# A change to a kernel

A Trainium2 kernel in Tile. Each change is traced through the code before it is run; then its result is given, and at the end why.

## The inputs

From the reference program:

~~~python
D_MODEL = 1024
BATCH = 1
SEQ = 1024
DEPTH = 1
D_MIX = D_MODEL
D_SSM = D_MIX // 2
D_ATTN = D_MIX // 2
SSM_GROUP_CH = 16
SSM_GROUPS = D_SSM // SSM_GROUP_CH
SSM_STATE = 64
HEAD_DIM = 64
N_HEADS = D_ATTN // HEAD_DIM
KV_HEADS = 2
Q_PER_KV = N_HEADS // KV_HEADS
WINDOW = 128
BLOCK = 128
D_PLE = 256
EPS = 1e-6
SPLIT_SIZES = (D_SSM, D_SSM, N_HEADS * HEAD_DIM, KV_HEADS * HEAD_DIM, KV_HEADS * HEAD_DIM, D_ATTN)
SPLIT_IDX = tuple(int(s) for s in np.cumsum(SPLIT_SIZES)[:-1])
D_IN = sum(SPLIT_SIZES)
kernel_name = "hymba_s5_swa_sink_alibi_layer"
_first_inputs = setup_inputs
_narrow_inputs = setup_inputs
~~~

The reference program's inputs, by name, type and shape:

~~~text
x: float32 [1, 1024, 1024]
p: float32 [1, 1, 1024, 256]
pre_norm_g: float32 [1, 1024]
w_in: float32 [1, 1024, 2304]
ssm_lam_re: float32 [1, 32, 64]
ssm_lam_im: float32 [1, 32, 64]
ssm_log_step: float32 [1, 32]
ssm_b_re: float32 [1, 32, 64, 16]
ssm_b_im: float32 [1, 32, 64, 16]
ssm_c_re: float32 [1, 32, 16, 64]
ssm_c_im: float32 [1, 32, 16, 64]
ssm_d: float32 [1, 512]
ssm_w_glu: float32 [1, 512, 512]
ssm_b_glu: float32 [1, 512]
attn_sinks: float32 [1, 8]
w_out: float32 [1, 1024, 1024]
post_norm_g: float32 [1, 1024]
pl_w_proj: float32 [1, 256, 1024]
pl_w_gate: float32 [1, 1024, 1024]
pl_b_gate: float32 [1, 1024]
~~~

## The kernel

This version passes the check below. Parts that the changes do not touch are left out, as marked.

~~~python
import math
from contextlib import ExitStack
from functools import partial
import numpy as np
import concourse.bass as bass
import concourse.tile as tile
from concourse import mybir
from concourse.masks import make_identity
F32 = mybir.dt.float32
F32R = mybir.dt.float32r
I32 = mybir.dt.int32
AF = mybir.ActivationFunctionType
ALU = mybir.AluOpType
AX = mybir.AxisListType
PSUM = bass.MemoryType.PSUM
DRAM = bass.MemoryType.DRAM
P = 128
D = 1024
T = 1024
KT = D // P
HALF = 512
G = 32
N = 64
PC = 16
CH = 8
NC = T // CH
EPS = 1e-6
HEADS = 8
NB = T // P
AHEAD = 20
BUFS = dict(t4=4, w_st=2, w_hi=4, w_lo=4, ta=2, mt=1, m=1, w=2, sw=2, qt=2, tz=2, co=2, si=2, u=2, e0=2, e1=1,
            coef=2, t7=2, stat=12, ps_mm=4, ps_tab=2, ps_w=1, ps_y=1)
MAGIC = 1.5 * 2.0**23
TWO_PI = 2.0 * math.pi
def _split_const(value, bits):
    m, e = math.frexp(value)
    return math.ldexp(math.floor(math.ldexp(m, bits)), e - bits)
PI_1 = _split_const(TWO_PI, 9)
PI_2 = _split_const(TWO_PI - PI_1, 11)
PI_3 = TWO_PI - PI_1 - PI_2
LN2_1 = _split_const(math.log(2.0), 11)
LN2_2 = math.log(2.0) - LN2_1
def layer_kernel(
    tc, x_in, xT, xS, pT, w_in, w_glu, w_out, w_gate, w_proj, vecs, sinks,
    lam_re, lam_im, log_step, bc, ssm_d, out,
):
    nc = tc.nc
    V, S, Q, PE = nc.vector, nc.scalar, nc.gpsimd, nc.tensor
    with ExitStack() as top:
        cp = top.enter_context(tc.tile_pool(name="const", bufs=1))
        mp = top.enter_context(tc.tile_pool(name="main", bufs=1))
        pp = top.enter_context(tc.tile_pool(name="psum", bufs=4, space=PSUM))
        dp = top.enter_context(tc.tile_pool(name="scratch", bufs=1, space=DRAM))
        w_in012 = [mp.tile([P, KT, P], F32, name="w_in012", tag="t4", bufs=BUFS["t4"]) for _ in range(3)]
        vec = cp.tile([P, 28], F32, name="vec")
        nc.scalar.dma_start(out=vec, in_=vecs)
        for i in range(3):
            nc.scalar.dma_start(out=w_in012[i][:, 0], in_=w_in[i][:, 0])
        ident = cp.tile([P, P], F32, name="ident")
        make_identity(nc, ident)
        g_pre, g_post = vec[:, 0:8], vec[:, 8:16]
        hb_gate = cp.tile([P, 8], F32, name="hb_gate")
        hb_glu = cp.tile([P, 4], F32, name="hb_glu")
        def t16(shape, dt, name):
            return mp.tile(shape, dt, name=name, tag="t16", bufs=7)
        def t4(shape, dt, name):
            return mp.tile(shape, dt, name=name, tag="t4", bufs=BUFS["t4"])
        def t2(shape, dt, name, tag):
            return mp.tile(shape, dt, name=name, tag=tag, bufs=BUFS[tag])
        def bank(tag, shape=(P, 512)):
            return pp.tile(list(shape), F32, name="ps_" + tag, tag=tag, bufs=BUFS["ps_" + tag])
        def split_to(hi, lo, t):
            S.activation(hi, t, AF.Copy)
            V.tensor_tensor(out=lo, in0=t, in1=hi.bitcast(F32), op=ALU.subtract)
        def load_part(hi, lo, src, ks, st=None):
            if st is None:
                st = t2([P, ks.stop - ks.start, P], F32, "w_st", "w_st")
            i = nc.sync.dma_start(out=st, in_=src[:, ks])
            split_to(hi, lo, st)
            return i
        w_last = []
        def load_split(src, kt):
            w = []
            for k in range(0, kt, 4):
                n = min(4, kt - k)
                hi = t2([P, n, P], F32R, "w_hi", "w_hi")
                lo = t2([P, n, P], F32R, "w_lo", "w_lo")
                w_last[:] = [load_part(hi, lo, src, slice(k, k + n))]
                w.append((hi, lo))
            return w
        def products(ps, w, act, ks, first=True, last=True):
            ah, al = act
            for n, (kw, ka) in enumerate(ks):
                wh, wl = (t[:, kw % 4, :] for t in w[kw // 4])
                f, l = first and n == 0, last and n == len(ks) - 1
                for h, o in enumerate(ps):
                    yield PE.matmul(o, lhsT=wh, rhs=ah(ka, h), start=f, stop=False)
                for h, o in enumerate(ps):
                    yield PE.matmul(o, lhsT=wh, rhs=al(ka, h), start=False, stop=False)
                for h, o in enumerate(ps):
                    yield PE.matmul(o, lhsT=wl, rhs=ah(ka, h), start=False, stop=l)
        def product(*args, **kw):
            for _ in products(*args, **kw):
                pass
        def by_half(tiles, n=4):
            return lambda k, h: tiles[k // n][:, k % n, h * HALF : (h + 1) * HALF]
        def over_partitions(sumsq, others):
            ps = bank("w")
            for t in range(8):
                PE.matmul(ps[:, t : t + 1], lhsT=sumsq[:, t * P : (t + 1) * P],
                          rhs=ones_col, start=True, stop=True)
                next(others, None)
            return ps[:, 0:8]
        def row_rstd(sums, name, between):
            v = cp.tile([P, 8], F32, name=name + "v")
            V.tensor_scalar(out=v, in0=sums, scalar1=1.0 / D, scalar2=EPS, op0=ALU.mult, op1=ALU.add)
            r = cp.tile([P, 8], F32, name=name + "r")
            V.tensor_scalar(out=r.bitcast(I32), in0=v.bitcast(I32), scalar1=-0.5, scalar2=float(0x5F3759DF), op0=ALU.mult, op1=ALU.add)
            V.tensor_scalar(out=v, in0=v, scalar1=-0.5, scalar2=None, op0=ALU.mult)
            e = cp.tile([P, 8], F32, name=name + "e")
            for _ in range(3):
                V.tensor_tensor(out=e, in0=r, in1=r, op=ALU.mult)
                V.tensor_tensor(out=e, in0=e, in1=v, op=ALU.mult)
                last = V.scalar_tensor_tensor(out=r, in0=e, scalar=1.5, in1=r, op0=ALU.add, op1=ALU.mult)
            if between:
                between(last)
            rb = t4([P, T], F32, name + "b")
            for h in range(2):
                pb = bank("yw"[h])
                for t in range(4):
                    PE.transpose(pb[:, t * P : (t + 1) * P],
                                 r[:, 4 * h + t : 4 * h + t + 1].broadcast_to([P, P]), ident)
                S.copy(out=rb[:, h * HALF : (h + 1) * HALF], in_=pb)
            return rb
        ones_col = cp.tile([P, 1], F32, name="ones_col")
        V.memset(ones_col, 1.0)
        S.activation(cp.tile([P, 1], F32, name="first"), ones_col, AF.Copy)
# ... lines 138 to 144 left out
        sums = cp.tile([P, 8], F32, name="sums")
        def place(k):
            return (x_st if k < 4 else x_sq)[:, k % 4, :]
        def load_x(k, t=slice(0, T)):
            st, hi, lo = place(k)[:, t], x_hi[k // 4][:, k % 4, t], x_lo[k // 4][:, k % 4, t]
            i = nc.sync.dma_start(out=st, in_=xT[k * P : (k + 1) * P, t])
            S.activation(hi, st, AF.Copy, scale=g_pre[:, k : k + 1])
            V.scalar_tensor_tensor(out=lo, in0=st, scalar=g_pre[:, k : k + 1],
                                   in1=hi.bitcast(F32), op0=ALU.mult, op1=ALU.subtract)
            return i
        def square_x(t):
            sq = place(t)
            i = nc.sync.dma_start(out=sq, in_=x_in[t * P : (t + 1) * P, :])
            S.activation(sq, sq, AF.Square, accum_out=sums[:, t : t + 1])
            return i
        u_dr = [dp.tile([P, CH, NC], F32, name=f"u_dr{c}") for c in range(4)]
        y_dr = [dp.tile([P, CH, NC], F32, name=f"y_dr{c}") for c in range(4)]
        z_dr = [dp.tile([P, CH, NC], F32, name=f"z_dr{c}") for c in range(4)]
        def by_step(t):
            return t.rearrange("p (c j) -> p c j", j=CH)
        def evac_u(c, ps):
            u_sb = t4([P, CH, NC], F32, "u_sb")
            for h, o in enumerate(ps):
                V.tensor_tensor(
                    out=u_sb[:, :, h * 64 : (h + 1) * 64].rearrange("p j c -> p c j"),
                    in0=by_step(o), in1=by_step(rstd[:, h * HALF : (h + 1) * HALF]), op=ALU.mult)
            nc.sync.dma_start(out=u_dr[c], in_=u_sb)
        def psum_pair(tag="mm"):
            return [bank(tag) for _ in range(2)]
        warm = bank("y")
        for _ in range(21):
            PE.transpose(warm[:, 0:P], ident, ident)
        w012 = []
        for i in range(2):
            w012.append([(t2([P, 4, P], F32R, "w_hi", "w_hi"), t2([P, 4, P], F32R, "w_lo", "w_lo")) for _ in range(2)])
        w2 = t16([P, 2, KT, P], F32R, "w_2")
        w012.append([(w2[:, 0, 4 * i : 4 * i + 4], w2[:, 1, 4 * i : 4 * i + 4]) for i in range(2)])
        ps012 = [psum_pair(), psum_pair(), psum_pair("tab")]
        def load_w(i, a, b):
            hi, lo = (t[:, a % 4 : a % 4 + b - a] for t in w012[i][a // 4])
            st = w_in012[i][:, a:b]
            if a:
                nc.sync.dma_start(out=st, in_=w_in[i][:, a:b])
            split_to(hi, lo, st)
        with tc.manual_schedule(engines={mybir.EngineType.Activation, mybir.EngineType.DVE}):
            load_x(0, slice(0, HALF))
            load_w(0, 0, 1)
# ... lines 192 to 204 left out
        def first_tiles(lo, hi):
            for h in range(2 if lo == 0 else 0):
                for i in range(3):
                    product([ps012[i][h]], w012[i], tuple(lambda k, _, f=f: f(k, h) for f in xact), [(0, 0)], last=False)
            for k in range(max(lo, 1), hi):
                for i in range(3):
                    product(ps012[i], w012[i], xact, [(k, k)], first=k == 0, last=k == KT - 1)
        chain, u_first = [], []
        with tc.manual_schedule(engines={mybir.EngineType.PE}):
            first_tiles(0, 4)
        def fourth_tile(ins):
            chain.append(ins)
            first_tiles(4, KT)
            with tc.high_priority():
                for ps in ps012:
                    u_sb = t4([P, CH, NC], F32, "u_sb")
                    for h, o in enumerate(ps):
                        S.copy(out=u_sb[:, :, h * 64 : (h + 1) * 64].rearrange("p j c -> p c j"), in_=by_step(o))
                    u_first.append(u_sb)
            w3.extend(load_split(w_in[3], KT))
            ps3.extend(psum_pair())
            product(ps3, w3, xact, [(k, k) for k in range(5)], last=False)
        w3, ps3 = [], []
        with tc.manual_schedule(engines={mybir.EngineType.PE}):
            with tc.high_priority():
                rstd = row_rstd(sums, "pre", fourth_tile)
            product(ps3, w3, xact, [(k, k) for k in range(5, KT)], first=False)
        with tc.high_priority():
            for c, u_sb in enumerate(u_first):
                V.tensor_tensor(out=u_sb, in0=u_sb, in1=rstd.rearrange("p (c j) -> p j c", j=CH), op=ALU.mult)
                nc.sync.dma_start(out=u_dr[c], in_=u_sb)
        def project(m):
            w = load_split(w_in[m], KT)
            ps = psum_pair()
            product(ps, w, xact, [(k, k) for k in range(KT)])
            return ps
        carved, carved_n = [], list(range(4))
        def small(shape, name):
            n = math.prod(shape[1:])
            if not carved or carved[1] + n > 512:
                carved[:] = [t2([P, 512], F32, "setup", ("co", "co", "si", "si")[carved_n.pop(0)]), 0]
            t = carved[0][:, carved[1] : carved[1] + n]
            carved[1] += n
            return t if len(shape) == 2 else t.rearrange("p (a b) -> p a b", b=shape[2])
        def kept(shape, name):
            return cp.tile(shape, F32, name=name)
        sgn = cp.tile([P, 1], F32, name="sgn")
# ... lines 252 to 257 left out
        for h in range(2):
            r = slice(64 * h, 64 * h + 64)
            nc.sync.dma_start(out=lam[r, 0, :], in_=lam_re)
            nc.sync.dma_start(out=lam[r, 1, :], in_=lam_im)
        nc.sync.dma_start(out=lst, in_=log_step.broadcast_to([P, G]))
        ddt = cp.tile([P, G], F32, name="ddt")
        nc.sync.dma_start(out=ddt, in_=ssm_d)
        setup_loads.close()
        def ts(o, i, s1, s2=None, op0=ALU.mult, op1=ALU.add):
            if s2 is None:
                V.tensor_scalar(out=o, in0=i, scalar1=s1, scalar2=None, op0=op0)
            else:
                V.tensor_scalar(out=o, in0=i, scalar1=s1, scalar2=s2, op0=op0, op1=op1)
        def tt(o, a, b, op):
            V.tensor_tensor(out=o, in0=a, in1=b, op=op)
        def stt(o, a, s, b, op0, op1):
            V.scalar_tensor_tensor(out=o, in0=a, scalar=s, in1=b, op0=op0, op1=op1)
        def exp_exact(x, n, name, minus_one=None):
# ... lines 276 to 293 left out
            return e
        step = exp_exact(lst, G, "st")
        ab = small([P, 2, G], "ab")
        tt(ab, lam, step.unsqueeze(1).broadcast_to([P, 2, G]), ALU.mult)
# ... lines 298 to 304 left out
        NA = 8
# ... lines 306 to 351 left out
        def cmul(o_re, o_im, a_re, a_im, b_re_, b_im_, shape, name):
            n = math.prod(shape[1:])
            def temp(tag):
                return t2([P, n], F32, name, tag).rearrange("p (a b) -> p a b", b=shape[2])
            t1, t2_, t3, t4_ = (temp(t) for t in ("qt", "qt", "w", "w"))
            tt(t1, a_re, b_re_, ALU.mult)
            tt(t2_, a_im, b_im_, ALU.mult)
            tt(t3, a_re, b_im_, ALU.mult)
            tt(t4_, a_im, b_re_, ALU.mult)
            tt(o_re, t1, t2_, ALU.subtract)
            tt(o_im, t3, t4_, ALU.add)
        def powers(lo, n, by):
            def b(t):
                return t[:, by : by + 1, :].broadcast_to([P, n, G])
            cmul(L_re[:, by + lo : by + lo + n, :], L_im[:, by + lo : by + lo + n, :],
                 L_re[:, lo : lo + n, :], L_im[:, lo : lo + n, :], b(L_re), b(L_im), [P, n, G], f"L{by}")
# ... lines 368 to 397 left out
        GB = 4
        WID = GB * NC
        def big(name, tag):
            return t2([P, WID], F32, name, tag)
        t7_dr = dp.tile([G // GB, GB, PC, 2 * CH, PC], F32, name="t7_dr")
# ... lines 403 to 407 left out
        last = cp.tile([P, PC], F32, name="last")
# ... lines 409 to 411 left out
        def of_in(L, c):
            return L[:, c * GB : c * GB + GB, :].unsqueeze(2).broadcast_to([P, GB, PC, CH])
        def of_out(L, c):
            return L[:, 1 : 1 + CH, c * GB : c * GB + GB].rearrange("p k g -> p g k").unsqueeze(3).broadcast_to([P, GB, CH, PC])
        def view_in(t):
            return t.rearrange("p (g q k) -> p g q k", k=CH, q=PC)
        def view_out(t):
            return t.rearrange("p (g k q) -> p g k q", k=CH, q=PC)
        def ev(t):
            return t.rearrange("p (g a b) -> p g a b", a=8, b=16)
        def per_in(b, n):
            return b["coef"][:, :, n, :].unsqueeze(3).broadcast_to([P, GB, PC, CH])
        def per_out(b, n):
            return b["coef"][:, :, n, :].unsqueeze(2).broadcast_to([P, GB, CH, PC])
        def inputs(b):
            c = b["c"]
            gs = slice(c * GB, (c + 1) * GB)
            U = b["U"] = t2([P, GB, NC], F32, "U", "u")
            nc.sync.dma_start(out=U, in_=u_dr[c // 2][(c % 2) * 64 : (c % 2) * 64 + 64].rearrange("(g q) j c -> (q j) g c", q=PC))
            coef = b["coef"] = t2([P, GB, 4, PC], F32, "coef", "coef")
            with tc.issue_after(loaded.ins):
                nc.sync.dma_start(out=coef, in_=bc[:, gs])
            t1, mt = big("t1", "ta"), big("mt", "mt")
            b["mt"] = mt
# ... lines 436 to 440 left out
            for g in range(GB):
                PE.transpose(ps[:, g * P : (g + 1) * P], mt[:, g * P : (g + 1) * P], ident)
            S.copy(out=m, in_=ps)
        def into_states(b):
# ... lines 445 to 448 left out
            for g in range(GB):
                PE.matmul(ps[:, g * NC : (g + 1) * NC], lhsT=m[:, g * P : (g + 1) * P], rhs=U[:, g, :],
                          start=True, stop=True)
            S.copy(out=w, in_=ps)
            b["w2"] = swapped(w, nc.scalar)
            ps = bank("tab")
            for g in range(GB):
                PE.matmul(ps[:, g * PC : (g + 1) * PC], lhsT=mt[:, g * P : (g + 1) * P],
                          rhs=coef[:, g, 2, :], start=True, stop=True)
            t7 = b["t7"] = t2([P, GB, PC], F32, "t7", "t7")
            tt(t7, last.unsqueeze(1).broadcast_to([P, GB, PC]),
               ddt[:, gs].unsqueeze(2).broadcast_to([P, GB, PC]), ALU.mult)
# ... lines 461 to 463 left out
            for g in range(GB):
                nc.sync.dma_start(out=bass.AP(tensor=t7_dr.tensor, offset=o + g * PC * n + n - PC, ap=[[n, PC], [-PC, CH], [1, PC]]), in_=t7[:, g, :])
            for g in range(GB):
                nc.sync.dma_start(out=tz[:, g * P : (g + 1) * P],
                                  in_=bass.AP(tensor=t7_dr.tensor, offset=o + g * PC * n + CH * PC, ap=[[n, PC], [-PC, CH], [1, P]]))
            a, qt = big("t2", "ta"), big("qt", "qt")
            tt(view_out(a), of_out(L_re, c), per_out(b, 2), ALU.mult)
            tt(view_out(qt), of_out(L_im, c), per_out(b, 3), ALU.mult)
# ... lines 472 to 476 left out
            def a_(t):
                return t[:, gs, :].unsqueeze(3).broadcast_to([P, GB, 8, 16])
            def b_(t):
                return t[:, gs, :].unsqueeze(2).broadcast_to([P, GB, 8, 16])
# ... lines 481 to 488 left out
        swaps = []
        def swapped(src, queue):
            dst = big("sw", "sw")
            queue.dma_start(out=dst[0:64], in_=src[64:128])
            swaps.append(queue.dma_start(out=dst[64:128], in_=src[0:64]))
            return dst
        def scan(b):
            w, w2, co, si, c = (b[n] for n in ("w", "w2", "co", "si", "c"))
            tt(w, w, co, ALU.mult)
            tt(w2, w2, si, ALU.mult)
            tt(w, w, w2, ALU.add)
            s = b["s"] = big("s", "w")
            for g in range(GB):
                V.tensor_tensor_scan(out=s[:, g * NC : (g + 1) * NC],
                                     data0=r8[:, c * GB + g : c * GB + g + 1].broadcast_to([P, NC]),
                                     data1=w[:, g * NC : (g + 1) * NC], initial=0.0, op0=ALU.mult, op1=ALU.add)
            b["s2"] = swapped(s, nc.sync)
        def outputs(b, behind):
            s, s2, co, si, c, U, tz, qt = (b[n] for n in ("s", "s2", "co", "si", "c", "U", "tz", "qt"))
            with ExitStack() as after:
                for i in behind:
                    after.enter_context(tc.issue_after(i.ins))
                tt(s, s, co, ALU.mult)
                tt(s2, s2, si, ALU.mult)
            tt(s, s, s2, ALU.subtract)
            y = t2([P, GB, NC], F32, "y", "sw")
            ps = bank("y")
            for g in range(GB):
                PE.matmul(ps[:, g * NC : (g + 1) * NC], lhsT=tz[:, g * P : (g + 1) * P], rhs=U[:, g, :],
                          start=True, stop=False)
                PE.matmul(ps[:, g * NC + 1 : (g + 1) * NC], lhsT=qt[:, g * P : (g + 1) * P],
                          rhs=s[:, g * NC : (g + 1) * NC - 1], start=False, stop=True)
            b["gelu"] = S.activation(y, ps.rearrange("p (g c) -> p g c", c=NC), AF.Gelu_apprx_tanh)
            for g in range(GB):
                r = (c % 2) * 64 + g * PC
                b["stored"] = nc.sync.dma_start(out=y_dr[c // 2][r : r + PC].rearrange("q i c -> i q c"), in_=y[:, g, :])
        def scaled(ps, t, scale=1.0):
            for h, o in enumerate(ps):
                hs = slice(h * HALF, (h + 1) * HALF)
                V.scalar_tensor_tensor(out=t[:, hs], in0=o, scalar=scale, in1=rstd[:, hs], op0=ALU.mult, op1=ALU.mult)
            return t
        def project_k():
            t = scaled(project(8), t4([P, T], F32, "k_f"))
            for kv in range(2):
                rows = slice(64 * kv, 64 * kv + 64)
                split_to(kk_hi[rows, kv, :], kk_lo[rows, kv, :], t[rows])
        def copy_k(kv, part):
            rows, other = slice(64 * kv, 64 * kv + 64), slice(64 - 64 * kv, 128 - 64 * kv)
            nc.sync.dma_start(out=part[other, kv, :].bitcast(F32), in_=part[rows, kv, :].bitcast(F32))
        def project_v():
            vt = scaled(project(9), t4([P, T], F32, "v_f"))
            for half in range(2):
                ps = bank("tab")
                for b in range(4):
                    PE.transpose(ps[:, b * P : (b + 1) * P], vt[:, (4 * half + b) * P : (4 * half + b + 1) * P], ident)
                S.copy(out=v_f[:, half * HALF : (half + 1) * HALF], in_=ps)
            V.tensor_tensor(out=v_step[:, P:T], in0=v_f[:, P:T], in1=v_f[:, 0 : T - P], op=ALU.subtract)
        def project_q(m):
            ps = project(14 + m)
            for h, o in enumerate(ps):
                hs = slice(h * HALF, (h + 1) * HALF)
                V.tensor_tensor(out=q_f[:, m, hs], in0=o, in1=rstd[:, hs], op=ALU.mult)
        def project_z_attn(m):
            t = scaled(project(10 + m), t4([P, T], F32, "z_half"), 0.5)
            z = z_att[:, m, :]
            S.activation(z, t, AF.Tanh)
            V.scalar_tensor_tensor(out=z, in0=z, scalar=1.0, in1=t, op0=ALU.add, op1=ALU.mult)
        def project_z_ssm(m):
            t = t4([P, CH, NC], F32, "z_half")
            for h, o in enumerate(project(4 + m)):
                hs = slice(h * HALF, (h + 1) * HALF)
                V.scalar_tensor_tensor(out=t[:, :, h * 64 : (h + 1) * 64].rearrange("p i c -> p c i"),
                                       in0=o.rearrange("p (c i) -> p c i", i=CH), scalar=0.5,
                                       in1=rstd[:, hs].rearrange("p (c i) -> p c i", i=CH), op0=ALU.mult, op1=ALU.mult)
            z = t4([P, CH, NC], F32, "z_tanh")
            S.activation(z, t, AF.Tanh)
            V.scalar_tensor_tensor(out=z, in0=z, scalar=1.0, in1=t, op0=ALU.add, op1=ALU.mult)
            nc.sync.dma_start(out=z_dr[m], in_=z)
        kk = t16([P, 2, 2, T], F32R, "kk")
        kk_hi, kk_lo = kk[:, 0], kk[:, 1]
        v_f = cp.tile([P, T], F32, name="v_f")
        v_step = cp.tile([P, T], F32, name="v_step")
# ... lines 571 to 574 left out
        k_copies = [partial(copy_k, kv, part) for kv in range(2) for part in (kk_hi, kk_lo)]
        with tc.high_priority(offset=AHEAD):
            inputs(batch[0])
            into_states(batch[0])
            phases(batch[0])
        project_k()
        tiles = ([project_v] + [partial(project_q, m) for m in range(4)] + [partial(project_z_attn, m) for m in range(4)]
                 + [partial(project_z_ssm, m) for m in range(2)])
        for c, b in enumerate(batch):
            with tc.high_priority(offset=AHEAD):
                following = batch[c + 1] if c + 1 < len(batch) else None
                if following:
# ... lines 587 to 592 left out
            for f in tiles[len(tiles) * c // len(batch) : len(tiles) * (c + 1) // len(batch)]:
                f()
                if k_copies and c > 1:
                    with tc.issue_after(w_last[0].ins):
                        k_copies.pop()()
        own = cp.tile([P, P], I32, name="own")
        Q.memset(own, 1)
        Q.affine_select(out=own, in_=own, compare_op=ALU.is_ge, fill=0, base=0, pattern=[[-1, P]], channel_multiplier=1)
        dist, near = (t2([P, P], F32, n, "coef") for n in ("dist", "near"))
        Q.iota(dist, pattern=[[-1, P]], base=P, channel_multiplier=1, allow_small_or_imprecise_dtypes=True)
        Q.iota(near, pattern=[[-1, P]], base=0, channel_multiplier=1, allow_small_or_imprecise_dtypes=True)
        V.copy_predicated(out=dist, mask=own, data=near)
        bias = [t2([P, 4, P], F32, "bias", "e0") for _ in range(2)]
        for h in range(HEADS):
            V.tensor_scalar(out=bias[h // 4][:, h % 4, :], in0=dist, scalar1=-8.0 * 2.0 ** (-(h + 1)), scalar2=None, op0=ALU.mult)
        sink = cp.tile([P, HEADS], F32, name="sink")
        nc.sync.dma_start(out=sink, in_=sinks.broadcast_to([P, HEADS]))
        V.tensor_scalar(out=sink, in0=sink, scalar1=-1.0, scalar2=None, op0=ALU.mult)
        own_t = cp.tile([P, P], F32, name="own_t")
        Q.memset(own_t, 1.0)
        Q.affine_select(out=own_t, in_=own_t, compare_op=ALU.is_ge, fill=0.0, base=0, pattern=[[1, P]], channel_multiplier=-1)
        def queries(b):
            qs = slice(b * P, (b + 1) * P)
            hi = t2([P, 4, P], F32R, "bq_hi", ("mt", "tz")[b % 2])
            lo = t2([P, 4, P], F32R, "bq_lo", ("m", "sw")[b % 2])
            split_to(hi, lo, q_f[:, :, qs])
            st = [t2([P, 4, P], F32R, "bq", t) for t in ("u", "si")]
            for kv in range(2):
                rows, other = slice(64 * kv, 64 * kv + 64), slice(64 - 64 * kv, 128 - 64 * kv)
                nc.gpsimd.dma_start(out=st[kv][rows].bitcast(F32), in_=hi[rows].bitcast(F32))
                nc.gpsimd.dma_start(out=st[kv][other].bitcast(F32), in_=lo[rows].bitcast(F32))
            return st
        def stat(name):
            return t2([P, 4], F32, name, "stat")
        class Unit:
            def __init__(self, i):
                self.b, self.half = divmod(i, 2)
                self.qs = slice(self.b * P, (self.b + 1) * P)
                self.ms = slice(2 * self.half, 2 * self.half + 2)
            def scores(self):
                b = self.b
                k0 = max(b - 1, 0) * P
                wk = b * P + P - k0
                self.sc = t2([P, 4, P + 1], F32, "sc", ("w", "co")[self.half])
                Q.tensor_copy(out=self.sc.rearrange("p (a b) s -> p a b s", a=2)[:, :, :, P],
                              in_=sink.rearrange("p (a b) -> p a b", a=2)[:, :, self.ms])
                self.ps = [bank("tab", (P, 2, 2 * P)) for _ in range(2)]
                for kv, ps in enumerate(self.ps):
                    for i in range(2):
                        o, l = ps[:, i, 0:wk], bq[b][kv][:, 2 * self.half + i, :]
                        PE.matmul(o, lhsT=l, rhs=kk_hi[:, kv, k0 : k0 + wk], start=True, stop=False)
                        PE.matmul(o, lhsT=l, rhs=kk_lo[:, kv, k0 : k0 + wk], start=False, stop=True)
                    if b == 0:
                        S.copy(out=self.sc[:, 2 * kv : 2 * kv + 2, 0:P], in_=ps[:, :, 0:P])
# ... lines 647 to 660 left out
                                           scalar=sink[:, h : h + 1], op0=ALU.add, op1=ALU.min, accum_out=mx[:, m : m + 1])
            def exponents(self):
                self.sm = stat("sm")
                for m in range(4):
                    S.activation(self.sc[:, m, :], self.sc[:, m, :], AF.Exp, bias=self.mx[:, m : m + 1], scale=-1.0,
                                 accum_out=self.sm[:, m : m + 1])
            def normalized(self):
                sc, sm = self.sc, self.sm
                V.reciprocal(out=sm, in_=sm)
                for m in range(4):
                    if self.half:
                        S.activation(sc[:, m, 0:P], sc[:, m, 0:P], AF.Copy, scale=sm[:, m : m + 1])
                    else:
                        V.tensor_scalar(out=sc[:, m, 0:P], in0=sc[:, m, 0:P], scalar1=sm[:, m : m + 1], scalar2=None, op0=ALU.mult)
            def transposed(self):
                pt = self.pt = bank("wy"[self.half])
                for m in range(4):
                    PE.transpose(pt[:, m * P : (m + 1) * P], self.sc[:, m, 0:P], ident)
                self.p = t2([P, 4, P], F32, "p", "ta")
                self.moved = S.copy(out=self.p, in_=pt.rearrange("p (m q) -> p m q", m=4))
            def parted(self):
                if self.b:
                    self.own = t2([P, 4, P], F32, "p_own", "qt")
                    V.tensor_tensor(out=self.own, in0=self.pt.rearrange("p (m q) -> p m q", m=4),
                                    in1=own_t.unsqueeze(1).broadcast_to([P, 4, P]), op=ALU.mult)
            def values(self):
                pv = self.pv = bank("wy"[self.half], (P, 2, P))
                parts = [(v_f, self.b - 1, self.p), (v_step, self.b, self.own)] if self.b else [(v_f, 0, self.p)]
                for n, (v, kb, p) in enumerate(parts):
                    for kv in range(2):
                        cols = slice(kb * P + 64 * kv, kb * P + 64 * kv + 64)
                        PE.matmul(pv[64 * kv : 64 * kv + 64], lhsT=v[:, cols], rhs=p[:, 2 * kv : 2 * kv + 2, :],
                                  start=n == 0, stop=n == len(parts) - 1)
            def gated(self):
                V.tensor_tensor(out=q_f[:, self.ms, self.qs], in0=self.pv, in1=z_att[:, self.ms, self.qs], op=ALU.mult)
        HC = CH // 2
        pieces = {}
        def at(n, f, *args):
            pieces.setdefault(n, []).append(partial(f, *args))
        ssm_end = batch[-1]
        def behind(i):
            return tc.issue_after(i.ins) if i else ExitStack()
        class SsmGate:
            def __init__(self, m, n):
                self.m = m
                at(n - 3, self.load)
                for k in range(KT):
                    at(n + k, self.multiply, k)
                for i, f in enumerate((self.scale, self.tanh, self.store)):
                    at(n + KT + i, f)
            def load(self):
                self.w = load_split(w_in[4 + self.m], KT)
            def multiply(self, k):
                if k == 0:
                    self.ps = psum_pair()
                product(self.ps, self.w, xact, [(k, k)], first=k == 0, last=k == KT - 1)
            def scale(self):
                t = self.t = t4([P, CH, NC], F32, "z_half")
                for h, o in enumerate(self.ps):
                    hs = slice(h * HALF, (h + 1) * HALF)
                    V.scalar_tensor_tensor(out=t[:, :, h * 64 : (h + 1) * 64].rearrange("p i c -> p c i"),
                                           in0=o.rearrange("p (c i) -> p c i", i=CH), scalar=0.5,
                                           in1=rstd[:, hs].rearrange("p (c i) -> p c i", i=CH), op0=ALU.mult, op1=ALU.mult)
            def tanh(self):
                self.z = t4([P, CH, NC], F32, "z_tanh")
                with behind(self.m == 3 and ssm_end["gelu"]):
                    S.activation(self.z, self.t, AF.Tanh)
            def store(self):
                V.scalar_tensor_tensor(out=self.z, in0=self.z, scalar=1.0, in1=self.t, op0=ALU.add, op1=ALU.mult)
                with behind(self.m == 3 and ssm_end["stored"]):
                    nc.sync.dma_start(out=z_dr[self.m], in_=self.z)
        class Glu:
            def __init__(self, hf, m, n):
                self.hf, self.m = hf, m
                at(n - 3, self.load)
                for k in range(2):
                    at(n + k, self.multiply, k)
                for i, f in enumerate((self.tanh, self.gate, self.split)):
                    at(n + 2 + i, f)
            def load(self):
                self.w = t2([P, 4, P], F32, "w_glu", "w_hi")
                with behind((self.hf, self.m) > (0, 1) and glu_in["last"]):
                    nc.sync.dma_start(out=self.w, in_=w_glu[self.m])
                self.zt = t4([P, 2, HALF], F32, "z_th")
                with behind(glu_in["last"]):
                    nc.sync.dma_start(out=self.zt[:, 0].rearrange("p (i c) -> p i c", i=HC), in_=z_dr[self.m][:, HC * self.hf : HC * self.hf + HC, :])
            def multiply(self, n):
                if n == 0:
                    self.ps = bank("mm")
                for k in (2 * n, 2 * n + 1):
                    PE.matmul(self.ps, lhsT=self.w[:, k, :], rhs=glu_in["y"][:, self.hf, k, :], start=k == 0, stop=k == 3)
            def tanh(self):
                S.activation(self.zt[:, 1], self.ps, AF.Tanh, bias=hb_glu[:, self.m : self.m + 1], scale=0.5)
            def gate(self):
                z, th = self.zt[:, 0], self.zt[:, 1]
                V.scalar_tensor_tensor(out=th, in0=th, scalar=1.0, in1=glu_in["y"][:, self.hf, self.m, :], op0=ALU.add, op1=ALU.mult)
                V.scalar_tensor_tensor(out=th, in0=th, scalar=0.5, in1=z, op0=ALU.mult, op1=ALU.mult)
            def split(self):
                hs = slice(self.hf * HALF, (self.hf + 1) * HALF)
                split_to(glu_out[0][:, self.m, hs], glu_out[1][:, self.m, hs], self.zt[:, 1])
        glu_in, glu_out = {}, []
        def load_y():
            y = glu_in["y"] = t16([P, 2, 4, HALF], F32, "y_all")
            for c, hf in [(c, hf) for c in range(4) for hf in range(2)]:
                with behind(swaps[-1]):
                    glu_in["last"] = nc.sync.dma_start(out=y[:, hf, c, :].rearrange("p (i c) -> p i c", i=HC), in_=y_dr[c][:, HC * hf : HC * hf + HC, :])
        n = 0
        for m in range(2, 4):
            SsmGate(m, n)
            n += KT
        at(n - 4, load_y)
        for hf in range(2):
            if hf == 0:
                at(n, lambda: glu_out.extend(t16([P, 4, T], F32R, f"m_{i}") for i in ("hi", "lo")))
            for m in range(4):
                Glu(hf, m, n)
                n += 2
        mixed = [None] * 2
        class OutHalf:
            def __init__(self, m, ns):
                self.m = m
                at(ns[0] - 3, self.load)
                for k, n in enumerate(ns):
                    at(n, self.multiply, k)
                at(ns[-1] + 1, self.store)
            def load(self):
                self.w = load_split(w_out[self.m][:, 0:4], 4)
            def multiply(self, k):
                if k == 0:
                    self.ps = psum_pair()
                product(self.ps, self.w, (by_half([glu_out[0]]), by_half([glu_out[1]])), [(k, k)], first=k == 0, last=k == 3)
            def store(self):
                if self.m % 4 == 0:
                    mixed[self.m // 4] = t16([P, 4, T], F32, "mixed")
                for h, o in enumerate(self.ps):
                    S.copy(out=mixed[self.m // 4][:, self.m % 4, h * HALF : (h + 1) * HALF], in_=o)
        for m in range(KT):
            OutHalf(m, [n, n + 1, n + 2, n + 6 + m] if m < 2 else range(n, n + 4))
            n += (3, 5)[m] if m < 2 else 4
        def run_pieces(lo, hi):
            for n in range(lo, hi):
                for f in pieces.get(n, ()):
                    f()
        units = [Unit(i) for i in range(2 * NB)]
        steps = ((Unit.gated, 14, 10), (Unit.values, 13, 9), (Unit.transposed, 7, 7), (Unit.parted, 7, 7), (Unit.normalized, 5, 5),
                 (Unit.exponents, 3, 3), (Unit.maxima, 1, 1), (Unit.scores, 0, 0))
        n, ahead, end = min(pieces), 1, max(pieces) + 1
        with tc.manual_schedule(engines={mybir.EngineType.PE}):
            bq = {0: queries(0)}
            run_pieces(n, ahead)
            n = ahead
            for t in range(4 * len(units) + steps[0][2]):
                for step, half, i in [(s, h, (t - lags[h]) // 4) for s, *lags in steps for h in range(2) if (t - lags[h]) % 4 == 0]:
                    if 0 <= i < len(units) and i % 2 == half:
                        with tc.high_priority(offset=AHEAD), behind(ssm_end["gelu"]):
                            step(units[i])
                if t % 8 == 1 and t // 8 + 1 < NB:
                    bq[t // 8 + 1] = queries(t // 8 + 1)
                if t % 8 != 5:
                    run_pieces(n, n + 1)
                    n += 1
            run_pieces(n, end)
        pls = []
        FIRST = 3
        def per_layer(m):
            if m < FIRST:
                w = load_split(w_proj[m], 2)
            else:
                w = [tuple(wp[:, n, m - FIRST] for n in range(2))]
            ps = psum_pair("tab" if m % 3 == 1 else "mm")
            yield from products(ps, w, (by_half([pt[:, 0]]), by_half([pt[:, 1]])), [(0, 0), (1, 1)])
            for o in ps:
                t = t2([P, HALF], F32, "pls", ("si", "u", "e0", "co", "tz", "qt", "w", "sw")[m])
                S.copy(out=t, in_=o)
                pls.append(t)
        pt = t16([P, 2, 2, T], F32R, "pt")
        for k in range(2):
            t = t4([P, T], F32, "p_st")
            nc.sync.dma_start(out=t, in_=pT[k * P : (k + 1) * P, :])
            split_to(pt[:, 0, k, :], pt[:, 1, k, :], t)
        for m in range(FIRST):
            for _ in per_layer(m):
                pass
        last_unit = ExitStack()
        last_unit.enter_context(tc.issue_after(units[-1].moved.ins))
        a_hi = t16([P, 4, T], F32R, "a_hi")
        a_lo = t16([P, 4, T], F32R, "a_lo")
        for b in range(NB):
            qs = slice(b * P, (b + 1) * P)
            split_to(a_hi[:, :, qs], a_lo[:, :, qs], q_f[:, :, qs])
        wp = t16([P, 2, KT - FIRST, 2, P], F32R, "wp")
        for a, b in ((FIRST, 6), (6, KT)):
            st = t4([P, b - a, 2, P], F32, "wp_st")
            nc.sync.dma_start(out=st, in_=w_proj[a:b].rearrange("m p k n -> p m k n"))
            split_to(wp[:, 0, a - FIRST : b - FIRST], wp[:, 1, a - FIRST : b - FIRST], st)
        last_unit.close()
        sumsq = t4([P, T], F32, "sumsq2")
        aact = (by_half([a_hi]), by_half([a_lo]))
        for m in range(KT):
            w = load_split(w_out[m][:, 4:KT], 4)
            ps = psum_pair("tab" if m % 3 == 1 else "mm")
            product(ps, w, aact, [(k, k) for k in range(4)])
# ... lines 863 to 865 left out
                def half(t):
                    return t.rearrange("p (j c) -> p j c", j=CH)[:, :, 64 * h : 64 * h + 64]
# ... lines 868 to 876 left out
        for i in range(2):
            load_part(*w2[i], w_gate[2], slice(4 * i, 4 * i + 4))
        w_first = [load_split(w_gate[m], KT) for m in range(2)] + [w2]
        h_hi, h_lo = zip(*[[t16([P, 4, T], F32R, f"h_{n}{i}") for n in ("hi", "lo")] for i in range(2)])
        hact = (by_half(h_hi), by_half(h_lo))
        lows = []
        def make_h(k):
            x2 = t4([P, T], F32, "x2")
            nc.sync.dma_start(out=x2, in_=xS[k * P : (k + 1) * P, :])
            for t in [slice(0, HALF), slice(HALF, T)] if k == 0 else [slice(0, T)]:
                hk = mixed[k // 4][:, k % 4, t]
                with ExitStack() as after:
                    if k:
                        after.enter_context(tc.issue_after((sums2 if k == 1 else lows[k - 2]).ins))
# ... lines 891 to 894 left out
                low = V.tensor_tensor(out=lo, in0=hk, in1=hi.bitcast(F32), op=ALU.subtract)
            lows.append(low)
            return sum2
        def finish(m, o, h, a=0, n=HALF):
            hs = slice(h * HALF + a, h * HALF + a + n)
            t = t2([P, HALF], F32, "o_t", "ta")[:, 0:n]
            S.activation(t, o, AF.Tanh, bias=hb_gate[:, m : m + 1], scale=0.5)
            V.scalar_tensor_tensor(out=t, in0=t, scalar=1.0, in1=pls[2 * m + h][:, a : a + n], op0=ALU.add, op1=ALU.mult)
            V.scalar_tensor_tensor(out=t, in0=t, scalar=0.5, in1=mixed[m // 4][:, m % 4, hs], op0=ALU.mult, op1=ALU.add)
            nc.sync.dma_start(out=out[m * P : (m + 1) * P, hs], in_=t)
        with tc.manual_schedule(engines={mybir.EngineType.PE}):
            others = (s for m in range(FIRST, KT) for s in per_layer(m))
            def some(n):
                for _ in range(n):
                    next(others)
            some(12)
            with tc.high_priority():
                rstd2 = row_rstd(over_partitions(sumsq, others), "post", lambda _: some(8))
            for _ in others:
                pass
            with tc.high_priority(offset=2 * AHEAD):
                sums2 = make_h(0)
                make_h(1)
            ps_first = [psum_pair("tab" if m == 2 else "mm") for m in range(3)]
            for k in range(KT):
                if k > 1:
                    with tc.high_priority(offset=2 * AHEAD):
                        make_h(k)
                for i in range(3):
# ... lines 924 to 927 left out
        for m in range(3, KT):
            w = load_split(w_gate[m], KT)
            ps = psum_pair("tab" if m % 3 == 2 else "mm")
            if m < KT - 1:
# ... lines 932 to 935 left out
            for h, a, n in ((0, 0, HALF), (1, 0, HALF // 2), (1, HALF // 2, HALF // 2)):
                o = ps[h] if a == 0 else bank("tab")
                piece = tuple(lambda k, _, f=f: f(k, h)[:, a : a + n] for f in hact)
                with tc.manual_schedule(engines={mybir.EngineType.PE}):
                    product([o[:, 0:n]], w, piece, [(k, k) for k in range(KT)])
                finish(m, o[:, 0:n], h, a, n)
def _blocks(w, kt):
    k, m = w.shape
    return np.ascontiguousarray(w.reshape(kt, P, m // P, P).transpose(2, 1, 0, 3))
def _pairs(a, axis):
    a = np.moveaxis(a, axis, 0)
    a = a.reshape((2, 4, 64) + a.shape[1:]).swapaxes(0, 1).reshape(a.shape)
    return np.moveaxis(a, 0, axis)
def kernel(x, p, pre_norm_g, w_in, ssm_lam_re, ssm_lam_im, ssm_log_step, ssm_b_re, ssm_b_im,
           ssm_c_re, ssm_c_im, ssm_d, ssm_w_glu, ssm_b_glu, attn_sinks, w_out, post_norm_g,
           pl_w_proj, pl_w_gate, pl_b_gate):
    import concourse.bacc as bacc
    from concourse.bass_utils import run_bass_kernel_spmd as run
    def c(a):
        return np.ascontiguousarray(a)
    x, p, w_in = np.asarray(x), np.asarray(p), np.asarray(w_in)[0]
    u, zs, q, k, v, za = np.split(w_in, [512, 1024, 1536, 1664, 1792], axis=1)
    w_in = np.concatenate([u, zs, k, v, _pairs(za, 1), _pairs(q, 1)], axis=1)
    wo = np.asarray(w_out)[0]
    wo = np.concatenate([wo[:512], _pairs(wo[512:], 0)], axis=0)
    def steps(a):
        return c(a.reshape(-1, NC, CH).transpose(0, 2, 1).reshape(-1, T))
    def cols(a):
        return np.asarray(a)[0].reshape(-1, P).T
    b_re, b_im = (np.asarray(a)[0].transpose(1, 0, 2) for a in (ssm_b_re, ssm_b_im))
    c_re, c_im = (np.asarray(a)[0].transpose(2, 0, 1) for a in (ssm_c_re, ssm_c_im))
    ins = {
        "x": c(x[0]), "xT": c(x[0].T), "xS": steps(x[0].T), "pT": steps(p[0, 0].T),
        "w_in": _blocks(w_in, 8), "w_glu": _blocks(np.asarray(ssm_w_glu)[0], 4),
        "w_out": _blocks(wo, 8), "w_gate": _blocks(np.asarray(pl_w_gate)[0], 8),
        "w_proj": _blocks(np.asarray(pl_w_proj)[0], 2),
        "vecs": c(np.concatenate([cols(pre_norm_g), cols(post_norm_g), cols(pl_b_gate), cols(ssm_b_glu)], axis=1)),
# ... lines 973 to 979 left out
    args = [nc.dram_tensor("in_" + n, a.shape, mybir.dt.from_np(a.dtype), kind="ExternalInput").ap() for n, a in ins.items()]
    out = nc.dram_tensor("out_T", (D, T), F32, kind="ExternalOutput").ap()
    with tile.TileContext(nc, schedule_with_timeline_sim=True) as tc:
        layer_kernel(tc, *args, out)
    r = run(nc, [{"in_" + n: a for n, a in ins.items()}], core_ids=[0])
    return c(r.results[0]["out_T"].reshape(D, CH, NC).transpose(2, 1, 0)).reshape(1, T, D)
~~~

## The check

Each version is built for the chip and then run in the instruction-level simulator with its race detector on. The run must end, and the outputs must be finite and agree with the reference within bounds. A version can fail by a data race, a semaphore race, a deadlock, NaN or inf, wrong values, a read of memory that it has not written, or a refusal by the build. The simulator fills memory that was never written with NaN and refuses most reads of bytes that still belong to an earlier tile. Tile gives a tile its slot at its first write; tiles of one tag take their slots in the order in which the code first writes them, while other ready work may be reordered; a deadlock over slots is found when the kernel is built.

## Change 1, to the kernel above

~~~diff
--- before.py
+++ after.py
@@ -78,6 +78,18 @@
             i = nc.sync.dma_start(out=st, in_=src[:, ks])
             split_to(hi, lo, st)
             return i
+        def load_blocks(src, kt):
+            st = []
+            for k in range(0, kt, 4):
+                st.append(t2([P, 4, P], F32, "w_st", "w_st"))
+                nc.sync.dma_start(out=st[-1], in_=src[:, k : k + 4])
+            return st
+        def split_blocks(st):
+            w = []
+            for t in st:
+                w.append(tuple(t2([P, 4, P], F32R, n, n) for n in ("w_hi", "w_lo")))
+                split_to(*w[-1], t)
+            return w
         w_last = []
         def load_split(src, kt):
             w = []
@@ -703,13 +715,16 @@
         class SsmGate:
             def __init__(self, m, n):
                 self.m = m
-                at(n - 3, self.load)
+                at(n - 5, self.load)
+                at(n - 2, self.halves)
                 for k in range(KT):
                     at(n + k, self.multiply, k)
                 for i, f in enumerate((self.scale, self.tanh, self.store)):
                     at(n + KT + i, f)
             def load(self):
-                self.w = load_split(w_in[4 + self.m], KT)
+                self.w = load_blocks(w_in[4 + self.m], KT)
+            def halves(self):
+                self.w = split_blocks(self.w)
             def multiply(self, k):
                 if k == 0:
                     self.ps = psum_pair()
@@ -732,7 +747,8 @@
         class Glu:
             def __init__(self, hf, m, n):
                 self.hf, self.m = hf, m
-                at(n - 3, self.load)
+                at(n - 4, self.load)
+                at(n - 1, self.load_gates)
                 for k in range(2):
                     at(n + k, self.multiply, k)
                 for i, f in enumerate((self.tanh, self.gate, self.split)):
@@ -741,6 +757,7 @@
                 self.w = t2([P, 4, P], F32, "w_glu", "w_hi")
                 with behind((self.hf, self.m) > (0, 1) and glu_in["last"]):
                     nc.sync.dma_start(out=self.w, in_=w_glu[self.m])
+            def load_gates(self):
                 self.zt = t4([P, 2, HALF], F32, "z_th")
                 with behind(glu_in["last"]):
                     nc.sync.dma_start(out=self.zt[:, 0].rearrange("p (i c) -> p i c", i=HC), in_=z_dr[self.m][:, HC * self.hf : HC * self.hf + HC, :])
@@ -779,12 +796,15 @@
         class OutHalf:
             def __init__(self, m, ns):
                 self.m = m
-                at(ns[0] - 3, self.load)
+                at(ns[0] - 5, self.load)
+                at(ns[0] - 2, self.halves)
                 for k, n in enumerate(ns):
                     at(n, self.multiply, k)
                 at(ns[-1] + 1, self.store)
             def load(self):
-                self.w = load_split(w_out[self.m][:, 0:4], 4)
+                self.w = load_blocks(w_out[self.m][:, 0:4], 4)
+            def halves(self):
+                self.w = split_blocks(self.w)
             def multiply(self, k):
                 if k == 0:
                     self.ps = psum_pair()
@@ -802,10 +822,10 @@
                 for f in pieces.get(n, ()):
                     f()
         units = [Unit(i) for i in range(2 * NB)]
-        steps = ((Unit.gated, 14, 10), (Unit.values, 13, 9), (Unit.transposed, 7, 7), (Unit.parted, 7, 7), (Unit.normalized, 5, 5),
+        steps = ((Unit.gated, 14, 10), (Unit.values, 13, 9), (Unit.transposed, 7, 7), (Unit.parted, 8, 8), (Unit.normalized, 5, 5),
                  (Unit.exponents, 3, 3), (Unit.maxima, 1, 1), (Unit.scores, 0, 0))
         n, ahead, end = min(pieces), 1, max(pieces) + 1
-        with tc.manual_schedule(engines={mybir.EngineType.PE}):
+        with tc.manual_schedule(engines={mybir.EngineType.PE, mybir.EngineType.DVE, mybir.EngineType.Activation}):
             bq = {0: queries(0)}
             run_pieces(n, ahead)
             n = ahead
~~~

### Trace

1. Hunks in order.
 - `load_blocks` / `split_blocks`: new helpers. They write `w_st` tiles by DMA, then `w_hi`/`w_lo` by `split_to`.
 - `SsmGate`: load moves from n-3 to n-5, and a new `halves` runs at n-2.
 - `Glu`: weight load moves from n-3 to n-4 (tag `w_hi`), and the `z_th` load moves to n-1 (tag `t4`).
 - `OutHalf`: load at ns[0]-5, `halves` at ns[0]-2.
 - `Unit.parted`: lag 7 becomes 8.
 - The loop's `manual_schedule` now holds DVE and Activation in code order as well as PE.

2. Names and shapes. `t2` and `split_to` stand above the new helpers. `w_in[4 + self.m]` has 8 k-blocks, so `load_blocks(.., KT)` makes two `[P, 4, P]` tiles. `w_out[m][:, 0:4]` with kt=4 makes one. `split_blocks` returns a list of (hi, lo) pairs, the form that `products` unpacks with `for t in w[kw // 4]`. `self.w` holds staging tiles until `halves` replaces it, and the first `multiply` comes two pieces after `halves`. The operands of `split_to` have the same dtypes and memories as before. `w_last` is no longer set by these loads. Its only printed reader is the `k_copies` block, which is traced earlier, after `project` calls that set it.

3. Piece numbers. SsmGate(2, 0): load -5, halves -2, multiplies 0..7, scale 8, tanh 9, store 10. SsmGate(3, 8): 3, 6, 8..15, 16, 17, 18. `load_y` is at 12. Glu starts at 16, 18, .. 30. OutHalf ns: [32,33,34,38], [35,36,37,42], 40..43, .. 60..63; loads 27, 30, 35, 39, 43, .. and halves 30, 33, 38, 42, 46, .. `min(pieces)` is -5, so `run_pieces(-5, 1)` covers the early load.

4. What can deadlock? With three engines in code order, data dependencies point forward in that order. A cycle therefore needs a first write that waits for a slot whose holder is last used later in code order. Each touched tag has to be counted that way.

5. `w_st`, 2 slots. The first SsmGate takes both at -5 and its `halves` reads both at -2; the second takes both at 3 and frees them at 6. No other `w_st` user sits in between. OutHalf 0 takes one at 27. At piece 30 its `halves` is registered before OutHalf 1's load, and two slots would suffice anyway. OutHalf 2 holds 35..38, OutHalf 3 39..42. At most two are live, so no split waits on itself.

6. `w_hi`, 4 slots. Two at -2, two at 6. Glu(0,0) at 12 needs a slot whose last reader is multiply k=3 at piece 3. Glu(0,1) at 14: piece 7. Glu(0,2) at 16 and (0,3) at 18: pieces 11 and 15. Glu(1,0) at 20 follows Glu(0,0)'s multiply at 17; Glu(1,3) at 26 follows Glu(0,3)'s at 23. OutHalf 0's halves at 30 follow Glu(1,0)'s at 25, OutHalf 3's at 42 follow Glu(1,3)'s at 31, and OutHalf 4's at 46 follow OutHalf 0's at 38. Every release precedes. `w_lo` has fewer users and the same order.

7. `t4`, 4 slots, one held by `rstd` (made by `rb = t4(...)`) until SsmGate(3).scale at 16. Pieces 8..10 add z_half and z_tanh: three live. Glu0's `z_th` at 15: two. z_half at 16: three. At 17, `rstd` has had its last printed read; z_tanh and then Glu1's `z_th` give Glu0, z_half, z_tanh, Glu1: exactly four. Store at 18 frees two. Glu2 at 19: three. Glu0 splits at 20, Glu3 enters at 21: three again. The steady state is three, fewer than the old n-3 start needed.

8. Is `z_th` data written in time? Glu3's `load_gates` at 21 reads `z_dr[3]`, stored at 18; Glu2's at 19 reads `z_dr[2]`, stored at 10. `tanh` writes `zt[:, 1]` at n+2, and `gate` reads `zt[:, 0]` at n+3, after the DMA at n-1. `load_y` is registered at 12 ahead of Glu(0,0).load, and `glu_in["last"]` exists before any `load_gates`.

9. `parted` at lag 8. Unit 2: transposed t=15, parted 16, values 21. Unit 3: 19, 20, 21. `values` takes `bank("wy"[half])`, one slot per tag, which needs the reads of `pt` done. For odd units parted at 4i+8 precedes values at 4i+9; for even units values is at 4i+13. Last: unit 15 parts at 68, values at 69. With the old lag it was also before; the new one still clears it by one step. `p_own` on `qt`, 2 slots: units 2 and 3 take t=16 and 20, both read at 21, unit 4 writes at 24.

10. Other unit tiles in code order. `p` on `ta`: taken at 7 and 11, read at 13, next at 15. `tab`, two banks: scores at 4i, with `maxima` at 4i+1 before the next scores at 4i+4; part of `maxima` is left out, but the lags are unchanged. `sc` per tag: 4i to 4i+7, next at 4i+8. `bq` on `u`/`si`: queries for b+1 at 8b+1, block b-1 last read at 8b-4. Next pv to pt: gated at 4i+14 or 4i+10, transposed of unit i+2 at 4i+15.

11. `mm`, 4 banks. Gate pairs 0..8 and 8..16; Glu singles freed at n+2; OutHalf 0 32..39, OutHalf 1 35..43, OutHalf 2 from 40. At 35 Glu's last bank was read at 32, so four hold. `t16`: x halves last read at 15, `m_hi`/`m_lo` first written by the split at 20. OutHalf k=3 at 38 follows Glu(1,3).split at 34.

12. Does an edge point backwards? `behind(ssm_end["gelu"])` and `ssm_end["stored"]` name instructions traced before the loop; `swaps[-1]` too. They add edges from earlier code to later code, so fixed ACT order cannot oppose them. Gelu's own tiles (`sw`, bank `y`) come earlier in their tags than any loop tile.

13. Races and PSUM. All accesses remain tile accesses, so Tile's semaphores cover them. `S.copy` and the DVE multiply read one `pt` bank; the Trainium skill's PSUM page makes concurrent reads by two engines a collision, and Tile serializes two engines in one bank within a tensor. The DVE multiply now merely follows by a step.

14. Weighing. No tag's size grows, and no slot wait runs against code order. The riskiest new access is the pair of `w_st` tiles held from load to `halves` together with fixed ACT/DVE order; `at(n - 2, self.halves)` before the next load at 3 closes it. Forecast: it should pass, with the residue of risk in the left-out lines of scores and maxima.

Verdict before the run: it passes the check (chance of passing: 86 in 100).

### Result

The version passed the check. It also gave the right result on a Trainium2 chip.

## Why change 1 passed

A near version deadlocked:

~~~text
DeadlockException: Deadlock detected!
Tile w_st_3008 (needed by I-3009, InstDMACopy from kernel.py::85) is waiting for a slot of tag 'w_st' (without tag= or offset=, a tile's tag is its name) of pool 'main' (bufs=2); all of that tag's slots are held by w_st_2831, w_st_2901.
Tile sc_2853 (needed by I-2854, InstTensorCopy from kernel.py::649) is waiting for a slot of tag 'w' of pool 'main' (bufs=2); all of that tag's slots are held by sc_2557, sc_2705.
Tile z_tanh_2609 (needed by I-2610, InstActivation from kernel.py::742) is waiting for a slot of tag 't4' of pool 'main' (bufs=4); all of that tag's slots are held by z_half_2597, z_th_2505, z_th_2553, z_th_2607.
[cut]
~~~

From that version to this one:

~~~diff
--- before.py
+++ after.py
@@ -749,4 +749,5 @@
                 self.hf, self.m = hf, m
                 at(n - 4, self.load)
+                at(n - 1, self.load_gates)
                 for k in range(2):
                     at(n + k, self.multiply, k)
@@ -757,4 +758,5 @@
                 with behind((self.hf, self.m) > (0, 1) and glu_in["last"]):
                     nc.sync.dma_start(out=self.w, in_=w_glu[self.m])
+            def load_gates(self):
                 self.zt = t4([P, 2, HALF], F32, "z_th")
                 with behind(glu_in["last"]):
~~~

The place that decides is tag `t4` with four slots while ACT and DVE run in code order. In the passing version `at(n - 1, self.load_gates)` takes Glu(0,0)'s `z_th` at piece 15. With `rstd` and `SsmGate(3)`'s `z_half` at 16, three slots are held. `rstd` is last read by that `scale`, so at 17 `z_tanh` and then Glu(0,1)'s `z_th` make exactly four: two `z_th`, `z_half`, `z_tanh`. `store` at 18 frees two.

In the near version `load` at n-4 also took `z_th`, at 12, 14 and 16. At 17 three `z_th` and `z_half` hold all slots. That is the message: `z_tanh_2609` waits on `z_half_2597, z_th_2505, z_th_2553, z_th_2607`. `z_half` ends only with `store`, which needs `z_tanh`. The first `z_th` ends only at `split`, piece 20, which follows Glu(0,0)'s `tanh` at 18, behind the stalled `z_tanh` on ACT. The waits for `w_st_3008` and `sc_2853` come later in code and likely follow from this stall.

The deciding rule, that a first write must not wait for a slot released later in the fixed order, comes from the code with the message.

The trace in hindsight. The forecast was right. Step 7 decided it: the recount of `t4` gives three at 16, exactly four at 17, two after 18, three at 19 and three at 21. The result settles the doubt over left-out lines in `maxima` in step 10 as far as building and running go. Step 11's `t16` count also leans on lines not printed. Step 7 did not try the loads at n-4, which would have shown the fifth claim on `t4`.

To carry over. When a change moves loads earlier and fixes engine order, count the slots of every tag whose first write moved, piece by piece, and require each release to precede the next claim in that order. Prefetch the weight, but take a tile that shares a scarce tag only when it is needed.
